# A change to a kernel

A Trainium2 kernel in Tile. Each change is traced through the code before it is run; then its result is given, and at the end why.

## The inputs

From the reference program:

~~~python
D_MODEL = 1024
BATCH = 1
SEQ = 128
DEPTH = 2
DEC_BATCH = 1
DEC_SEQ = 512
PAST_LEN = 128
GRID_W = 64
N_HEADS = 16
HEAD_DIM = D_MODEL // N_HEADS
D_RNN = D_MODEL // 2
RNN_HEADS = 8
RNN_BLOCK = D_RNN // RNN_HEADS
CONV_W = 4
D_FOURIER = D_MODEL // 2
FOURIER_GROUPS = 4
FOURIER_CH = D_FOURIER // FOURIER_GROUPS
D_IN_EVEN = 2 * D_RNN + D_FOURIER
D_OUT_EVEN = D_RNN + D_FOURIER
D_FF = 4 * D_MODEL
NA_ROWS = 8
NA_COLS = 16
C_SCALE = 8.0
N_EVEN = (DEPTH + 1) // 2
N_ODD = DEPTH // 2
ALPHA = (2 * DEPTH) ** 0.25
BETA = (8 * DEPTH) ** -0.25
LN_EPS = 1e-5
kernel_name = "hybrid_diffusion_rglru_fnet_natten_step"
~~~

The reference program's inputs, by name, type and shape:

~~~text
x_prompt: float32 [1, 128, 1024]
x_sample: float32 [1, 512, 1024]
c: float32 [1, 1024]
state_lru: float32 [1, 1, 2, 512]
cache_k: float32 [1, 1, 16, 128, 64]
cache_v: float32 [1, 1, 16, 128, 64]
c_ctx: float32 [1024]
ada_w: float32 [2, 1024, 6144]
ada_b: float32 [2, 6144]
ln1_g: float32 [2, 1024]
ln1_b: float32 [2, 1024]
ln2_g: float32 [2, 1024]
ln2_b: float32 [2, 1024]
w1: float32 [2, 1024, 4096]
b1: float32 [2, 4096]
w2: float32 [2, 4096, 1024]
b2: float32 [2, 1024]
e_w_in: float32 [1, 1024, 1536]
e_b_in: float32 [1, 1536]
e_conv_w: float32 [1, 4, 512]
e_conv_b: float32 [1, 512]
e_w_r: float32 [1, 2, 8, 64, 64]
e_b_r: float32 [1, 2, 512]
e_w_i: float32 [1, 2, 8, 64, 64]
e_b_i: float32 [1, 2, 512]
e_lam: float32 [1, 2, 512]
e_w_out: float32 [1, 1024, 1024]
e_b_out: float32 [1, 1024]
o_w_qkv: float32 [1, 1024, 3072]
o_b_qkv: float32 [1, 3072]
o_rpb: float32 [1, 16, 15, 31]
o_w_out: float32 [1, 1024, 1024]
o_b_out: float32 [1, 1024]
~~~

## The kernel

This version passes the check below. Parts that the changes do not touch are left out, as marked.

~~~python
import math
from contextlib import ExitStack
import numpy as np
import concourse.bass as bass
import concourse.tile as tile
from concourse import mybir
F32 = mybir.dt.float32
F32R = mybir.dt.float32r
AF = mybir.ActivationFunctionType
OP = mybir.AluOpType
PSUM = bass.MemoryType.PSUM
DRAM = bass.MemoryType.DRAM
D = 1024
TS = 512
TP = 128
T = TS + TP
NT = 5
DR = 512
DFF = 4096
NFB = 4
H = 16
HD = 64
GA = 384
GB = T - GA
ALPHA = 4.0 ** 0.25
EPS = 1e-5
CSCALE = 8.0
MASKED = -1e30
LN_ACT = 2
TAIL_POS = 2
PUMP_POS = 0
HT_PRI = 0
LEAD = 3
GC = 3
ADA_FIN = 2
X_FIRST = 3
W_AT = (2, 0, 0)
W_BY = (3, 3, 3, 3)
ADA_MLP = 2
PLAIN = 6
EARLY_P = (0, 1)
EARLY = 4
LN_HI = "pool"
LN_LO = ("dve", "dve")
PC_C = 0
PC_BIN = 16
PC_CW = 24
PC_CB = 40
PC_BR = 44
PC_BI = 52
PC_LAM = 60
PC_ST = 68
PC_B1 = 76
PC_BQ = 140
PC_BK = 148
PC_ADA = 156
PC_N = 172
(V_BOUT, V_LN1G0, V_LN1B0, V_LN2G0, V_LN2B0, V_B20, V_BV, V_BO, V_LN1G1, V_LN1B1, V_LN2G1, V_LN2B1, V_B21,
 V_BFOUR) = range(14)
def stream_plan():
    u = []
    u += [("in", m) for m in range(4)]
    u += [("gate", 0)]
    u += [("four", k) for k in range(4)]
# ... lines 65 to 80 left out
class Slots:
    def __init__(self, pool, tag, n):
        self.pool, self.tag, self.count = pool, tag, 0
        self.free = list(range(n))
    def get(self, shape, dtype=F32, last=False):
        i = self.free.pop(-1 if last else 0)
        self.count += 1
        t = self.pool.tile(shape, dtype, name=f"{self.tag}{i}_{self.count}", tag=f"{self.tag}{i}", bufs=1)
        return Slot(self, i, t)
class Slot:
    def __init__(self, mgr, i, t):
        self.mgr, self.i, self.t = mgr, i, t
    def done(self):
        assert self.i is not None
        self.mgr.free.append(self.i)
        self.i = None
class Half:
    def __init__(self, slot, i, left):
        self.slot, self.t, self.left = slot, slot.t[:, i], left
    def done(self):
        self.left.pop()
        if not self.left:
            self.slot.done()
class Kern:
    AHEAD = 2
    def __init__(self, ctx, nc, tc, a):
        self.nc, self.tc, self.a = nc, tc, a
        sb = ctx.enter_context(tc.tile_pool(name="sb", bufs=1))
        ps = ctx.enter_context(tc.tile_pool(name="ps", bufs=1, space=PSUM))
        dr = ctx.enter_context(tc.tile_pool(name="dr", bufs=1, space=DRAM))
        self.sb = sb
        self.R = Slots(sb, "R", 6)
        self.raw = Slots(sb, "raw", 3)
        self.sp = Slots(sb, "sp", 4)
        self.vec = Slots(sb, "vec", 4)
        self.n = Slots(sb, "n", 6)
        self.acc = Slots(sb, "acc", 1)
        self.bank = Slots(ps, "bank", 8)
        self.small_i = 0
        self.gscr = dr.tile([2, 2, 2, D], F32, name="gscr")
        self.xscr = dr.tile([NT, 128, D], F32, name="xscr")
        self.xsum = [[dr.tile([128, 512], F32, name=f"xsum{t}_{n}") for n in range(2)] for t in range(NT)]
        self.plan = stream_plan()
        self.pos = 0
        self.dma_pos = 0
        self.split_pos = 0
        self.sub = 0
        self.raws = []
        self.ready = []
        self.seen = 0
        self.extra = []
        self.ada_every = 0
        self.ada_done = set()
    def small(self, shape, dtype=F32, bufs=4, tag="sm"):
        self.small_i += 1
        return self.sb.tile(shape, dtype, name=f"{tag}_{self.small_i}", tag=tag, bufs=bufs)
    def psum(self, shape=None):
        return self.bank.get(shape or [128, 512])
    @staticmethod
    def paired(key):
        return key[0] == "w1" and key[2] >= PLAIN
    def split_unit(self, s, src, cols):
        self.nc.scalar.activation(s.t[:, 0, :cols], src[:, :cols], AF.Copy)
        self.nc.vector.tensor_tensor(out=s.t[:, 1, :cols], in0=src[:, :cols],
                                     in1=s.t[:, 0, :cols].bitcast(F32), op=OP.subtract)
    def pump(self):
        while self.raws:
            key = self.plan[self.split_pos] if self.split_pos < len(self.plan) else None
            pair = self.paired(key)
            if len(self.ready) >= (3 if pair else self.AHEAD) or not (self.sp.free or self.extra):
                break
            if pair and self.sub == 0 and len(self.raws) < 2:
                break
            s = self.sp.get([128, 2, 1024], F32R) if self.sp.free else self.extra.pop(0)
            if pair:
                self.split_pair(s)
            else:
# ... lines 158 to 161 left out
                self.split_pos += 1
            self.ready.append(s)
            self.fetch()
        self.fetch()
    def split_pair(self, s):
        nc = self.nc
        r = self.raws
        if self.sub == 0:
            r0, r1 = r[0].t, r[1].t
            self.sums = [self.vec.get([128, 1024]) for _ in range(2)]
            s1, s2 = (self.sums[0].t[:, i * 512:(i + 1) * 512] for i in range(2))
            s3, s4 = (self.sums[1].t[:, i * 512:(i + 1) * 512] for i in range(2))
            self.split_unit(s, r0, 1024)
            nc.gpsimd.tensor_tensor(out=s1, in0=r1[:, :512], in1=r1[:, 512:], op=OP.add)
            nc.gpsimd.tensor_tensor(out=s2, in0=s1, in1=r0[:, :512], op=OP.subtract)
            nc.gpsimd.tensor_tensor(out=s3, in0=r0[:, :512], in1=r1[:, :512], op=OP.subtract)
            nc.gpsimd.tensor_tensor(out=s4, in0=r0[:, 512:], in1=s2, op=OP.subtract)
            r.pop(0).done()
        elif self.sub < 3:
            self.split_unit(s, self.sums[self.sub - 1].t, 1024)
            self.sums[self.sub - 1].done()
        else:
            self.split_unit(s, r[0].t[:, 512:], 512)
# ... lines 185 to 187 left out
    def next_sub(self):
        if not self.ready:
            self.pump()
        s = self.ready.pop(0)
        self.pump()
        return s
    def add_extra(self):
        if self.raws:
            r = self.R.get([128, 2, 2, 1024], F32R)
            left = [0, 0]
            self.extra = [Half(r, i, left) for i in range(2)]
            self.pump()
    def fetch(self, n=8):
        while self.raw.free and self.dma_pos < len(self.plan) and n > 0:
            n -= 1
            r = self.raw.get([128, 1024])
            cols = 384 if self.plan[self.dma_pos] == ("dft", 2) else 1024
            self.nc.sync.dma_start(out=r.t[:, :cols], in_=self.a["wts"][self.dma_pos][:, :cols])
            self.raws.append(r)
            self.dma_pos += 1
    def next(self, key):
        self.seen += 1
        for _ in range(self.ada_every):
            next(self.ada, None)
        assert self.plan[self.pos] == key, (self.plan[self.pos], key)
        self.pos += 1
        if not self.ready:
            self.pump()
        s = self.ready.pop(0)
        self.pump()
        return s
    def mm(self, out, lhsT, rhs, start, stop):
        self.nc.tensor.matmul(out, lhsT, rhs, start=start, stop=stop)
    def ws_steps(self, key, src, groups, nk=8):
        s = self.next(key)
        outs = [self.psum() for _ in groups]
        for k in range(nk):
            wh, wl = s.t[:, 0, k * 128:(k + 1) * 128], s.t[:, 1, k * 128:(k + 1) * 128]
            hi, lo = src(k)
            for (c0, c1), o in zip(groups, outs):
                self.mm(o.t[:, :c1 - c0], wh, hi[:, c0:c1], k == 0, False)
                self.mm(o.t[:, :c1 - c0], wh, lo[:, c0:c1], False, False)
            for (c0, c1), o in zip(groups, outs):
                self.mm(o.t[:, :c1 - c0], wl, hi[:, c0:c1], False, k == nk - 1)
            if k < nk - 1:
                yield None
        s.done()
        yield outs
    def ws(self, key, src, groups=((0, GA), (GA, T)), nk=8):
        for r in self.ws_steps(key, src, groups, nk):
            pass
        return r
    def ws_part(self, key, src, g, prev):
        s = self.next(key) if prev is None else prev[0]
        o = self.psum()
        v = o.t[:, :g[1] - g[0]]
        for k in range(8):
            wh, wl = s.t[:, 0, k * 128:(k + 1) * 128], s.t[:, 1, k * 128:(k + 1) * 128]
            hi, lo = src(k)
            self.mm(v, wh, hi[:, g[0]:g[1]], k == 0, False)
            self.mm(v, wh, lo[:, g[0]:g[1]], False, False)
            self.mm(v, wl, hi[:, g[0]:g[1]], False, k == 7)
        if prev is None:
            return s, o
        s.done()
        return [prev[1], o]
    def tok_mm(self, o, s, kk, k, src, t, start, stop):
        hi, lo = src(k)
        wh, wl = s.t[:, 0, kk * 512:(kk + 1) * 512], s.t[:, 1, kk * 512:(kk + 1) * 512]
        c = slice(t * 128, (t + 1) * 128)
        self.mm(o, hi[:, c], wh, start, False)
        self.mm(o, hi[:, c], wl, False, False)
        self.mm(o, lo[:, c], wh, False, stop)
    def tok_k_outer(self, keys, ks, src, tiles=range(NT)):
        outs = {}
        last = len(keys) - 1
        for i, key in enumerate(keys):
            s = self.next(key)
            for t in tiles:
                if i == 0:
                    outs[t] = self.psum()
                for kk in range(2):
                    self.tok_mm(outs[t].t, s, kk, ks[i] * 2 + kk, src, t, i == 0 and kk == 0,
                                i == last and kk == 1)
            s.done()
        return outs
    def units_all(self, keys):
        return [self.next(k) for k in keys]
    def load_vec(self, i, n=D):
        v = self.vec.get([128, 1024])
        src = self.a["vecs"]
        self.nc.sync.dma_start(out=v.t[:, :n], in_=bass.AP(tensor=src.tensor, offset=src.offset + i * D,
                                                           ap=[[0, 128], [1, n]]))
        return v
    def load_gates(self, l, which):
        g = []
        for cond in range(2):
            v = self.vec.get([128, 1024])
            self.nc.sync.dma_start(out=v.t[:, :D], in_=self.gscr[l, which, cond:cond + 1, :].to_broadcast([128, D]))
            g.append(v)
        return g
    def split_to(self, hi, lo, src, eng="act", lo_eng="dve"):
        if eng == "act":
            self.nc.scalar.activation(hi, src, AF.Copy)
        else:
            self.nc.gpsimd.tensor_scalar(hi, src, 1.0, 0.0, op0=OP.mult, op1=OP.add)
        (self.nc.vector if lo_eng == "dve" else self.nc.gpsimd).tensor_tensor(
            out=lo, in0=src, in1=hi.bitcast(F32), op=OP.subtract)
    def rstd(self, src, gran=512):
        nc = self.nc
        st = self.small([128, 2, 6], tag="bn", bufs=3)
        for i in range(2):
            nc.vector.bn_stats(st[:, i, :], src[:, i * 512:(i + 1) * 512])
        mv = self.small([128, 2], tag="mv", bufs=4)
        nc.vector.bn_aggr(mv, st)
        rs = self.small([128, 2], tag="rs", bufs=4)
        nc.vector.tensor_scalar(rs[:, 0:1], mv[:, 1:2], EPS, None, op0=OP.add)
        nc.gpsimd.tensor_tensor(out=rs[:, 1:2], in0=rs[:, 0:1], in1=self.mhalf, op=OP.pow)
        return mv[:, 0:1], rs[:, 1:2]
    def ada_setup(self):
        nc = self.nc
        s = self.small([128, 8, 32], tag="cx", bufs=2)
        nc.vector.memset(s, 0.0)
        nc.scalar.activation(s[:, :, 0:2], self.pack[:, PC_C:PC_C + 16].rearrange("p (k c) -> p k c", c=2), AF.Silu)
        self.s = s
        self.mod = [self.sb.tile([128, 4, 2, 8], F32, name=f"mod{l}", tag=f"mod{l}") for l in range(2)]
    def ada_load(self, l, g, k, half, dst):
        c0 = g * 2048 + half * 1024
        self.nc.sync.dma_start(out=dst, in_=self.a["ada_w"][l, k * 128:(k + 1) * 128, c0:c0 + 1024])
    def ada_mm(self, bank, k, half, w):
        for q in range(2):
            g = half * 2 + q
            self.mm(bank[g * 32:(g + 1) * 32, :], self.s[:, k, :], w[:, q * 512:(q + 1) * 512], k == 0, k == 7)
    def ada_finish(self, l, g, bank):
# ... lines 322 to 330 left out
        for part in range(2):
            g0 = 2 * part
            dst = {(0, 0): 0, (0, 1): 1, (1, 1): 2, (2, 0): 3}.get((g, part))
            if dst is None:
                which = 0 if g == 1 else 1
                for gg in range(2):
                    nc.gpsimd.dma_start(
                        out=self.gscr[l, which, :, gg * 512:(gg + 1) * 512],
                        in_=row[(g0 + gg) * 32:(g0 + gg) * 32 + 2, :])
# ... lines 340 to 343 left out
            v = tr.t.rearrange("p (j r) -> p r j", j=4)
            for cond in range(2):
                for gg in range(2):
                    nc.vector.tensor_scalar(self.mod[l][:, dst, cond, gg * 4:gg * 4 + 4],
                                            v[:, (g0 + gg) * 32 + cond, :], float(dst % 2), None, op0=OP.add)
            tr.done()
        ab.done()
    def ada_gen(self, groups):
# ... lines 352 to 354 left out
        def fill():
            nonlocal i
            while i < len(todo) and len(q) < 2:
                w = self.n.get([128, 1024], last=i >= 2)
                self.ada_load(*todo[i], w.t)
                q.append(w)
                i += 1
        fill()
        yield
        bank = fin = prev = None
        for l, g, k, half in todo:
# ... lines 366 to 371 left out
            if k == 7 and half == 1:
                fin = self.ada_finish(l, g, bank)
                next(fin)
            if half == 1:
                yield
                if k == ADA_FIN and fin is not None:
                    next(fin, None)
                    fin = None
                    self.ada_done.add(prev)
            if k == 7:
                prev = (l, g)
        if fin is not None:
            next(fin, None)
            self.ada_done.add(prev)
    def ada_sum_gen(self, l):
        nc = self.nc
        todo = [(p, k) for p in range(6) for k in range(8)]
        q = []
        i = 0
        def fill():
            nonlocal i
            while i < len(todo) and len(q) < 2:
                w = self.n.get([128, 1024], last=i >= 2)
                p, k = todo[i]
                nc.sync.dma_start(out=w.t, in_=self.a["ada_w"][l, k * 128:(k + 1) * 128, p * 1024:(p + 1) * 1024])
                q.append(w)
                i += 1
        fill()
        yield
        acc = fin = None
        for p, k in todo:
            if fin is not None:
                next(fin, None)
            w = q.pop(0)
            if k == 0:
                acc = self.acc.get([128, 2, 1024])
            f = [self.s[:, k, cond:cond + 1] for cond in range(2)]
            if k == 0:
                nc.vector.tensor_scalar(acc.t[:, 0, :], w.t, f[0], None, op0=OP.mult)
                nc.scalar.activation(acc.t[:, 1, :], w.t, AF.Copy, scale=f[1])
            else:
                nc.vector.scalar_tensor_tensor(acc.t[:, 0, :], w.t, f[0], acc.t[:, 0, :], op0=OP.mult, op1=OP.add)
                nc.scalar.activation(w.t, w.t, AF.Copy, scale=f[1])
                nc.gpsimd.tensor_tensor(out=acc.t[:, 1, :], in0=acc.t[:, 1, :], in1=w.t, op=OP.add)
            w.done()
            fill()
            if k == 7:
                fin = self.ada_sum_finish(l, p, acc)
            yield
        for _ in fin:
            yield
    def ada_sum_finish(self, l, p, acc):
        nc = self.nc
        ab = self.n.get([128, 1024])
        b = self.a["ada_b"]
        for cond in range(2):
            nc.sync.dma_start(out=ab.t[cond * 64:(cond + 1) * 64, :512], in_=bass.AP(
                tensor=b.tensor, offset=b.offset + l * 6144 + p * 1024, ap=[[512, 2], [0, 32], [1, 512]]))
        bank = self.psum()
        for cond in range(2):
            for hf in range(2):
                g = cond * 2 + hf
                self.mm(bank.t[g * 32:(g + 1) * 32, :], self.ones, acc.t[:, cond, hf * 512:(hf + 1) * 512], True, True)
        acc.done()
        row = ab.t[:, 512:1024]
        nc.vector.tensor_tensor(out=row, in0=bank.t, in1=ab.t[:, :512], op=OP.add)
        bank.done()
        yield
        dst = {0: 0, 1: 1, 3: 2, 4: 3}.get(p)
        if dst is None:
            for cond in range(2):
                for hf in range(2):
                    g = cond * 2 + hf
                    nc.gpsimd.dma_start(out=self.gscr[l, p // 3, cond:cond + 1, hf * 512:(hf + 1) * 512],
                                        in_=row[g * 32:g * 32 + 1, :])
        else:
# ... lines 448 to 450 left out
            v = tr.t.rearrange("p (j r) -> p r j", j=4)
            for cond in range(2):
                for hf in range(2):
                    nc.vector.tensor_scalar(self.mod[l][:, dst, cond, hf * 4:hf * 4 + 4],
                                            v[:, (cond * 2 + hf) * 32, :], float(dst % 2), None, op0=OP.add)
            tr.done()
        ab.done()
        if p == 5:
            self.ada_done |= {(l, 1), (l, 2)}
    def ada_flush(self, l):
        while not {(l, 1), (l, 2)} <= self.ada_done:
            next(self.ada, None)
    def evac_gated(self, o, x, t, n, gates, sums=None):
        nc = self.nc
        c = slice(n * 512, (n + 1) * 512)
        tmp = self.n.get([128, 1024])
        nc.vector.tensor_tensor(out=tmp.t[:, :512], in0=o.t, in1=gates[t // 4].t[:, c], op=OP.mult)
        o.done()
        if sums is None:
            nc.gpsimd.tensor_tensor(out=x[:, t, c], in0=x[:, t, c], in1=tmp.t[:, :512], op=OP.add)
        else:
            nc.vector.scalar_tensor_tensor(x[:, t, c], tmp.t[:, :512], 1.0, x[:, t, c], op0=OP.mult, op1=OP.add,
                                           accum_out=sums[:, n:n + 1])
        tmp.done()
    def make_base(self, x, gates, bias, tmp_done=None):
        nc = self.nc
        for cond in range(2):
            gb = self.n.get([128, 1024])
            nc.gpsimd.tensor_tensor(out=gb.t, in0=gates[cond].t[:, :D], in1=bias.t[:, :D], op=OP.mult)
            for t in (range(4) if cond == 0 else range(4, 5)):
                nc.vector.scalar_tensor_tensor(x[:, t, :], x[:, t, :], ALPHA, gb.t, op0=OP.mult, op1=OP.add)
            gb.done()
    def ln_var(self, src, m):
        nc = self.nc
        nc.scalar.activation(self.junk, src, AF.Square, bias=m[:, 2:3], accum_out=m[:, 4:5])
        nc.vector.tensor_scalar(m[:, 5:6], m[:, 4:5], 1.0 / D, EPS, op0=OP.mult, op1=OP.add)
        nc.gpsimd.tensor_tensor(out=m[:, 3:4], in0=m[:, 5:6], in1=self.mhalf, op=OP.pow)
    def ln_tail(self, x, t, m, gv, bv, keep):
        nc = self.nc
# ... lines 490 to 505 left out
    def ln_norm(self, src):
        nc = self.nc
        mu, rs = self.rstd(src)
        nb = self.small([128, 1], tag="nb", bufs=4)
        nc.vector.scalar_tensor_tensor(nb, mu, -1.0, rs, op0=OP.mult, op1=OP.mult)
        n = self.n.get([128, 1024])
        nc.scalar.activation(n.t, src, AF.Identity, bias=nb, scale=rs)
        return n
    def ln_to_hT(self, n, t, l, which, hT):
        with self.tc.high_priority(HT_PRI):
            self.ln_to_hT_(n, t, l, which, hT)
    def ln_to_hT_(self, n, t, l, which, hT):
        nc = self.nc
        cond = t // 4
# ... lines 520 to 541 left out
    def chunks(regs):
        return lambda k: (regs[k // 4].t[:, k % 4, 0, :], regs[k // 4].t[:, k % 4, 1, :])
    def start(self):
        nc, a = self.nc, self.a
        self.pack = self.sb.tile([128, PC_N], F32, name="pack", tag="pack")
        self.ident = self.sb.tile([128, 128], F32, name="ident", tag="ident")
        self.mhalf = self.sb.tile([128, 1], F32, name="mhalf", tag="mhalf")
        nc.vector.memset(self.mhalf, -0.5)
        self.ones = self.sb.tile([128, 32], F32, name="ones", tag="ones")
        nc.vector.memset(self.ones, 1.0)
        self.junk = self.sb.tile([128, D], mybir.dt.bfloat16, name="junk", tag="junk")
        self.sel = self.sb.tile([128, 4], F32, name="sel", tag="sel")
# ... lines 554 to 558 left out
        def load_x(t):
            nc.sync.dma_start(out=x.t[:, t, :], in_=a["x0"][t * 128:(t + 1) * 128, :])
        def load_q(q):
            for i in range(q * 4, q * 4 + 4):
                nc.sync.dma_start(out=ws[i], in_=a["ada0"][i])
# ... lines 564 to 624 left out
        hT = [self.R.get([128, 4, 2, T], F32R)]
        outs = [[self.psum(), self.psum()] for _ in range(3)]
        first = []
        def prod(i, c, h):
            wh = first[i].t[:, 0, c * 128:(c + 1) * 128]
            wl = first[i].t[:, 1, c * 128:(c + 1) * 128]
            for (c0, c1), o in zip(((0, GA), (GA, T)), outs[i]):
                v = o.t[:, :c1 - c0]
                self.mm(v, wh, h[:, 0, c0:c1], c == 0, False)
                self.mm(v, wh, h[:, 1, c0:c1], False, False)
            for (c0, c1), o in zip(((0, GA), (GA, T)), outs[i]):
                self.mm(o.t[:, :c1 - c0], wl, h[:, 0, c0:c1], False, c == 7)
# ... lines 637 to 667 left out
    def conv(self, outs, cc, xc, xhl):
        nc = self.nc
        p = self.pack
        xp = self.n.get([128, 1024])
        b = p[:, PC_BIN + cc:PC_BIN + cc + 1]
        for c0, c1 in ((0, 2), (514, 518), (646, 647)):
            nc.gpsimd.memset(xp.t[:, c0:c1], 0.0)
        nc.scalar.activation(xp.t[:, 2:2 + GA], outs[0].t[:, :GA], AF.Identity, bias=b)
        nc.scalar.activation(xp.t[:, 2 + GA:2 + TS], outs[1].t[:, :TS - GA], AF.Identity, bias=b)
        nc.scalar.activation(xp.t[:, 518:646], outs[1].t[:, TS - GA:GB], AF.Identity, bias=b)
        for o in outs:
            o.done()
        w = [p[:, PC_CW + cc * 4 + k:PC_CW + cc * 4 + k + 1] for k in range(4)]
        cb = p[:, PC_CB + cc:PC_CB + cc + 1]
        for o0, i0, n in ((0, 0, TS), (TS, 516, TP)):
            d = xc[:, o0:o0 + n]
            nc.vector.tensor_scalar(d, xp.t[:, i0:i0 + n], w[0], cb, op0=OP.mult, op1=OP.add)
            for k in range(1, 4):
                nc.vector.scalar_tensor_tensor(d, xp.t[:, i0 + k:i0 + k + n], w[k], d, op0=OP.mult, op1=OP.add)
        xp.done()
        self.split_to(xhl[:, 0, :], xhl[:, 1, :], xc)
# ... lines 689 to 708 left out
    def rg(self, hf, RI, A, XC):
        nc = self.nc
        js = [(d, c2, d * 2 + c2, d * 4 + hf * 2 + c2) for c2 in range(2) for d in range(2)]
        for d, c2, j, col in js:
            r = RI[:, j, 0, :]
            nc.gpsimd.tensor_tensor(out=RI[:, j, 1, :], in0=RI[:, j, 1, :], in1=XC[:, hf * 2 + c2, :], op=OP.mult)
            nc.scalar.activation(A[j], r, AF.Exp, scale=self.nsp8[:, col:col + 1])
            nc.scalar.activation(r, r, AF.Tanh, scale=self.sp8[:, col:col + 1])
            a2 = self.n.get([128, 1024])
            nc.scalar.activation(a2.t[:, :T], A[j], AF.Square)
            nc.vector.scalar_tensor_tensor(r, a2.t[:, :T], 1.0, r, op0=OP.add, op1=OP.mult)
            a2.done()
        for d, c2, j, col in js:
# ... lines 722 to 733 left out
            fin = T - 1 if d == 0 else TS
            nc.gpsimd.tensor_copy(self.newst[:, col:col + 1], h[:, fin:fin + 1])
            if d == 1:
                nc.gpsimd.tensor_tensor(out=XC[:, hf * 2 + c2, :], in0=RI[:, c2, 1, :], in1=h, op=OP.add)
    def softplus_consts(self):
        nc = self.nc
        lam = self.pack[:, PC_LAM:PC_LAM + 8]
        w = self.sb.tile([128, 7, 8], F32, name="spw", tag="spw")
        e, s, s2, q, p, self.sp8, self.nsp8 = (w[:, i, :] for i in range(7))
        nc.vector.tensor_scalar(q, lam, -1.0, None, op0=OP.mult)
        nc.vector.tensor_tensor(out=q, in0=q, in1=lam, op=OP.min)
        nc.scalar.activation(e, q, AF.Exp)
        nc.vector.tensor_scalar(s, e, 2.0, None, op0=OP.add)
        nc.vector.reciprocal(s, s)
        nc.vector.tensor_tensor(out=s, in0=s, in1=e, op=OP.mult)
        nc.vector.tensor_tensor(out=s2, in0=s, in1=s, op=OP.mult)
        nc.vector.tensor_scalar(p, s2, 1.0 / 17, 1.0 / 15, op0=OP.mult, op1=OP.add)
        for c in (13, 11, 9, 7, 5, 3, 1):
            nc.vector.tensor_tensor(out=p, in0=p, in1=s2, op=OP.mult)
            nc.vector.tensor_scalar(p, p, 1.0 / c, None, op0=OP.add)
        nc.vector.tensor_tensor(out=p, in0=p, in1=s, op=OP.mult)
        nc.vector.tensor_scalar(q, lam, -1.0, 0.0, op0=OP.mult, op1=OP.max)
        nc.vector.scalar_tensor_tensor(p, p, 2.0, q, op0=OP.mult, op1=OP.add)
        nc.vector.tensor_scalar(self.sp8, p, CSCALE, None, op0=OP.mult)
        nc.vector.tensor_scalar(self.nsp8, p, -CSCALE, None, op0=OP.mult)
    def to_grid(self, hi, lo, full):
        def perm(v):
            return v[:, :TS].rearrange("p (r u c) -> p u r c", r=8, u=8)
        def flat(v):
            return v[:, :TS].rearrange("p (u r c) -> p u r c", r=8, u=8)
        self.split_to(flat(hi), flat(lo), perm(full))
        self.split_to(hi[:, TS:], lo[:, TS:], full[:, TS:])
    def even_mixer(self, hT, first):
        nc = self.nc
        src = self.chunks(hT)
        self.newst = self.sb.tile([128, 8], F32, name="newst", tag="newst")
        XCG = self.R.get([128, 2, 4, T])
        XC, XG = XCG.t[:, 0], XCG.t[:, 1]
        xh = self.R.get([128, 4, 2, T], F32R)
        self.softplus_consts()
        self.ada_every = 1
        for cc in range(3):
            self.conv(first[cc], cc, XC[:, cc, :], xh.t[:, cc])
        outs = self.ws(("in", 3), src)
        self.conv(outs, 3, XC[:, 3, :], xh.t[:, 3])
        A = [self.vec.get([128, 1024]) for _ in range(4)]
        Av = [v.t[:, :T] for v in A]
        RI = self.R.get([128, 4, 2, T])
        self.gates_mm(0, xh.t[:, 0:2], RI.t)
        self.rg(0, RI.t, Av, XC)
        RI.done()
        gb = self.n.get([128, 1024])
        vecs = self.a["vecs"]
        nc.sync.dma_start(out=gb.t[:, :512], in_=bass.AP(tensor=vecs.tensor, offset=vecs.offset + V_BFOUR * D,
                                                         ap=[[0, 128], [1, 512]]))
        U = self.R.get([128, NT, 2, 512], F32R)
        outs = self.tok_k_outer([("four", k) for k in range(4)], range(4), src)
        for t in range(NT):
            f = self.n.get([128, 1024])
            nc.vector.tensor_tensor(out=f.t[:, :512], in0=outs[t].t, in1=gb.t[:, :512], op=OP.add)
            outs[t].done()
            self.split_to(U.t[:, t, 0, :], U.t[:, t, 1, :], f.t[:, :512], eng="pool")
            f.done()
        gb.done()
        RI = self.R.get([128, 4, 2, T])
# ... lines 799 to 804 left out
        def gate_chunk(cc):
            outs = self.ws(("in", 4 + cc), src)
            b = self.pack[:, PC_BIN + 4 + cc:PC_BIN + 5 + cc]
            for (c0, c1), o in zip(((0, GA), (GA, T)), outs):
                nc.scalar.activation(XG[:, cc, c0:c1], o.t[:, :c1 - c0], AF.Identity, bias=b)
                o.done()
        for cc in range(GC):
            gate_chunk(cc)
        UT = self.R.get([128, 4, 2, T], F32R)
# ... lines 814 to 824 left out
        for s in d:
            s.done()
        d = self.next(("dft", 2))
        w = d.t
        for cc in range(4):
# ... lines 830 to 843 left out
        YA = self.R.get([128, 4, 2, T], F32R)
# ... lines 845 to 853 left out
        gates = self.load_gates(0, 0)
# ... lines 855 to 860 left out
    def yb_out(self, UT, d):
# ... lines 862 to 865 left out
        for cc in range(4):
            A, B = self.psum(), self.psum()
# ... lines 868 to 890 left out
        d.done()
    def tail_first(self, key, ks, src, outs, first=NT):
        self.add_extra()
        u = [self.next(key(0, ks[0]))]
        for i in range(2):
            if i == 1:
                u.append(self.next(key(0, ks[1])))
            for t in range(first):
                if i == 0:
                    outs[t] = self.psum()
                for kk in range(2):
                    self.tok_mm(outs[t].t, u[i], kk, ks[i] * 2 + kk, src, t, i == 0 and kk == 0, False)
                yield
            if first == NT:
                u[i].done()
        for t in range(first, NT):
            outs[t] = self.psum()
            for i in range(2):
                for kk in range(2):
                    self.tok_mm(outs[t].t, u[i], kk, ks[i] * 2 + kk, src, t, i == 0 and kk == 0, False)
                if t == NT - 1:
                    u[i].done()
                yield
    def tail(self, key, ks, src, x, gates, vg, vb, l, which, hT, fill, outs=None):
        if outs is None:
            outs = {}
            for _ in self.tail_first(key, ks, src, outs):
                pass
        units = [(n, k, self.next(key(n, k))) for n, k in [(0, ks[2]), (0, ks[3])] + [(1, k) for k in ks]]
        pend = []
        for t in range(NT):
            sums = self.small([128, 8], tag="ln", bufs=12)
            o = outs[t]
            for i, (n, k, s) in enumerate(units):
                if i == 2:
                    o = self.psum()
                for kk in range(2):
                    self.tok_mm(o.t, s, kk, k * 2 + kk, src, t, i == 2 and kk == 0, i in (1, 5) and kk == 1)
                if t == NT - 1:
                    s.done()
                    if PUMP_POS == 0:
                        self.pump()
                if i in (1, 5):
                    self.evac_gated(o, x, t, n, gates, sums)
                if i == TAIL_POS and len(pend) == 2:
                    self.ln_to_hT(pend[0][0], pend[0][1], l, which, hT)
                    pend.pop(0)
            w = self.ln_tail(x, t, sums, vg, vb, hT is not None)
            self.pump()
            if hT is not None:
                pend.append((w, t))
            else:
                fill(t)
        return [(lambda p=p: self.ln_to_hT(p[0], p[1], l, which, hT)) for p in pend]
    def mlp_evac(self, outs, l, m, dst):
        nc = self.nc
        b = self.pack[:, PC_B1 + l * 32 + m:PC_B1 + l * 32 + m + 1]
        f = self.n.get([128, 1024])
        v = f.t[:, :T]
        for (c0, c1), o in zip(((0, GA), (GA, T)), outs):
            nc.scalar.activation(v[:, c0:c1], o.t[:, :c1 - c0], AF.Identity, bias=b)
            o.done()
        nc.vector.scalar_tensor_tensor(v, v, 0.0, v, op0=OP.max, op1=OP.mult)
        self.split_to(dst[:, 0, :], dst[:, 1, :], v)
        f.done()
    HT = T // 2
    def block_mm(self, s, off, B, c0):
        o = self.psum()
        v = o.t[:, :self.HT]
        for c in range(4):
            w = slice(off + c * 128, off + (c + 1) * 128)
            hi, lo = B.t[:, c, 0, c0:c0 + self.HT], B.t[:, c, 1, c0:c0 + self.HT]
            self.mm(v, s.t[:, 0, w], hi, c == 0, False)
            self.mm(v, s.t[:, 0, w], lo, False, False)
            self.mm(v, s.t[:, 1, w], hi, False, c == 3)
        return o, v
    def token_sums(self, hT):
        nc = self.nc
        H2 = self.HT
        T12, T34 = (self.R.get([128, 4, 2, T], F32R) for _ in range(2))
        def full(i, j, g):
            f = self.n.get([128, 1024])
            v = f.t[:, :2 * H2].rearrange("p (c q) -> p c q", c=2)
            hi, lo = (hT[i].t[:, 2 * g:2 * g + 2, w, j * H2:(j + 1) * H2].bitcast(F32) for w in range(2))
            nc.gpsimd.tensor_tensor(out=v, in0=hi, in1=lo, op=OP.add)
            return f, v
        def put(dst, j, g, v):
            hi, lo = (dst.t[:, 2 * g:2 * g + 2, w, j * H2:(j + 1) * H2] for w in range(2))
            self.split_to(hi, lo, v)
        for g in range(2):
            fa, a = full(0, 1, g)
            fb, t1 = full(0, 0, g)
            nc.vector.tensor_tensor(out=t1, in0=a, in1=t1, op=OP.subtract)
            put(T12, 0, g, t1)
            fc, t2 = full(1, 1, g)
            nc.vector.tensor_tensor(out=a, in0=t2, in1=a, op=OP.subtract)
            put(T34, 0, g, a)
            fa.done()
            nc.vector.tensor_tensor(out=t2, in0=t2, in1=t1, op=OP.subtract)
            put(T12, 1, g, t2)
            fb.done()
            fd, t4 = full(1, 0, g)
            nc.vector.tensor_tensor(out=t4, in0=t2, in1=t4, op=OP.subtract)
            put(T34, 1, g, t4)
            fc.done()
            fd.done()
        return T12, T34
    def w1_pair(self, l, m, hT, sums, dst):
        nc = self.nc
        H2 = self.HT
        T12, T34 = sums
        b = [self.pack[:, PC_B1 + l * 32 + m + i:PC_B1 + l * 32 + m + i + 1] for i in range(2)]
        f = [self.n.get([128, 1024]) for _ in range(2)]
        c11, c12, t1 = (f[0].t[:, i * H2:(i + 1) * H2] for i in range(3))
        c21, c22, u2 = (f[1].t[:, i * H2:(i + 1) * H2] for i in range(3))
        assert self.plan[self.pos][0] == "w1" and self.plan[self.pos][1:] == (l, m), self.plan[self.pos]
        self.pos += 2
        stt, tt = nc.vector.scalar_tensor_tensor, nc.vector.tensor_tensor
        def out(i):
            v = f[i].t[:, :T]
            nc.vector.scalar_tensor_tensor(v, v, 0.0, v, op0=OP.max, op1=OP.mult)
            self.split_to(dst[i][:, 0, :], dst[i][:, 1, :], v, lo_eng=("dve", "pool")[i])
            f[i].done()
        s = self.next_sub()
        o, p = self.block_mm(s, 0, hT[0], 0)
        nc.scalar.activation(t1, p, AF.Copy)
        o.done()
        o, p = self.block_mm(s, 512, hT[1], 0)
        stt(c11, p, b[0], t1, op0=OP.add, op1=OP.add)
        o.done()
        s.done()
        s = self.next_sub()
        o, p = self.block_mm(s, 512, T12, H2)
        tt(out=u2, in0=p, in1=t1, op=OP.add)
        o.done()
        o5, p5 = self.block_mm(s, 0, T12, 0)
        tt(out=c12, in0=p5, in1=u2, op=OP.add)
        s.done()
        s = self.next_sub()
        o, p = self.block_mm(s, 0, T34, 0)
        stt(c21, p, b[1], u2, op0=OP.add, op1=OP.add)
        o.done()
        tt(out=c22, in0=p5, in1=c21, op=OP.add)
        o5.done()
        o, p = self.block_mm(s, 512, hT[1], H2)
        stt(c12, p, b[0], c12, op0=OP.add, op1=OP.add)
        o.done()
        s.done()
        s = self.next_sub()
        out(0)
        o, p = self.block_mm(s, 0, T34, H2)
        tt(out=c21, in0=c21, in1=p, op=OP.subtract)
        o.done()
        s.done()
        self.pump()
        out(1)
    def evac_sum(self, o, t, n, gates):
        nc = self.nc
        tmp = self.n.get([128, 1024])
        nc.vector.tensor_tensor(out=tmp.t[:, :512], in0=o.t, in1=gates[t // 4].t[:, n * 512:(n + 1) * 512], op=OP.mult)
        o.done()
        nc.gpsimd.dma_start(out=self.xsum[t][n], in_=tmp.t[:, :512], accum_op=OP.add)
        tmp.done()
    def mlp(self, l, x, hT, pending, ln2, nxt_hT, out_cb):
        nc = self.nc
        src = self.chunks(hT)
        gates = sums = None
        self.ada_every = 0
        for b in range(NFB):
            h1 = [self.R.get([128, 4, 2, T], F32R)]
            early = {}
            if b == 0:
                for m in range(EARLY):
                    early[m] = self.ws_part(("w1", l, m), src, (0, GA), None)
                    for i in range(2):
                        if m == EARLY_P[i]:
                            pending[i]()
                gates = self.load_gates(l, 1)
                b2 = self.load_vec(V_B20 if l == 0 else V_B21)
                sums = self.token_sums(hT)
                self.make_base(x.t, gates, b2)
                b2.done()
                for t in range(NT):
                    for n in range(2):
                        nc.sync.dma_start(out=self.xsum[t][n], in_=x.t[:, t, n * 512:(n + 1) * 512])
                x.done()
                if l == 0:
                    self.ada = self.ada_sum_gen(1)
                    next(self.ada)
            h1.append(self.R.get([128, 4, 2, T], F32R))
            hs = self.chunks(h1)
            m = 0
            while m < 8:
                if self.paired(("w1", l, b * 8 + m)):
                    self.w1_pair(l, b * 8 + m, hT, sums, [h1[(m + i) // 4].t[:, (m + i) % 4] for i in range(2)])
                    m += 2
                    continue
                if m in early:
                    outs = self.ws_part(None, src, (GA, T), early[m])
                else:
                    outs = self.ws(("w1", l, b * 8 + m), src)
                self.mlp_evac(outs, l, b * 8 + m, h1[m // 4].t[:, m % 4])
                m += 1
            if b < NFB - 1:
                self.ada_every = ADA_MLP if l == 0 else 0
                for n in range(2):
                    outs = self.tok_k_outer([("w2", l, b, n, k) for k in range(4)], range(4), hs)
                    for t in range(NT):
                        self.evac_sum(outs[t], t, n, gates)
                self.ada_every = 0
            else:
                for r in [*hT, *sums]:
                    r.done()
                x = self.R.get([128, NT, D])
                for t in range(NT):
                    for n in range(2):
                        nc.sync.dma_start(out=x.t[:, t, n * 512:(n + 1) * 512], in_=self.xsum[t][n])
                vg, vb = self.load_vec(ln2[0]), self.load_vec(ln2[1])
                if l == 0:
                    self.ada_flush(1)
                new = [self.R.get([128, 4, 2, T], F32R) for _ in range(2)] if nxt_hT else None
                pend = self.tail(lambda n, k: ("w2", l, b, n, k), range(4), hs, x.t, gates, vg, vb, l + 1, 0, new,
                                 out_cb and (lambda t: out_cb(x, t)))
                vg.done()
                vb.done()
                for g in gates:
                    g.done()
            for r in h1:
                r.done()
        return new, pend, x
    KEY0 = (0, 64, 192, 256)
    OWN = (0, 64, 192, 256)
    NBR = (128, 320, 320, 128)
    CTX = (256, 192, 64, 0)
    BIAS = (((0, 256, 512), (256, 384, 192)), ((0, 320, 0), (320, 384, 448)),
            ((0, 64, 0), (64, 384, 192)), ((0, 128, 192), (128, 384, 768)))
    def vproj(self, hf, src, V, bv):
        nc = self.nc
        units = self.units_all([("v", hf, k) for k in range(4)])
        for t in range(NT):
            o = self.psum()
            for k in range(4):
                for kk in range(2):
                    self.tok_mm(o.t, units[k], kk, k * 2 + kk, src, t, k == 0 and kk == 0, k == 3 and kk == 1)
                if t == NT - 1:
                    units[k].done()
            nc.vector.tensor_tensor(out=V.t[:, t * 512:(t + 1) * 512], in0=o.t, in1=bv.t[:, hf * 512:(hf + 1) * 512],
                                    op=OP.add)
            o.done()
            yield
        for i, b in ((0, 1), (1, 2)):
            dst = V.t[:, 2560 + i * 512:3072 + i * 512]
            nc.gpsimd.tensor_copy(dst[0:64, :], V.t[0:64, (b + 1) * 512:(b + 2) * 512])
            nc.gpsimd.tensor_copy(dst[64:128, :], V.t[64:128, (b - 1) * 512:b * 512])
        nc.gpsimd.dma_start(out=self.a["new_v"][8 * hf:8 * hf + 8].rearrange("h s d -> s h d"),
                            in_=V.t[:, 4 * 512:5 * 512].rearrange("s (h d) -> s h d", h=8))
    def vctx_load(self, hf, V):
        self.nc.sync.dma_start(out=V.t[:, 3584:4096].rearrange("s (h d) -> s h d", h=8),
                               in_=self.a["cache_v"][8 * hf:8 * hf + 8].rearrange("h s d -> s h d"))
    def proj(self, j, src, qk, st):
        nc = self.nc
        kc = self.small([128, 2, 64], tag="kc", bufs=1)
        nc.sync.dma_start(out=kc, in_=self.a["cache_k"][2 * j:2 * j + 2].rearrange("h s d -> s h d"))
        for ty, key in enumerate(("q", "k")):
            for r in self.ws_steps((key, j), src, ((0, GA), (GA, T))):
                if r is None:
                    yield
            f = self.n.get([128, 1024])
            v = f.t[:, :T]
# ... lines 1160 to 1163 left out
            for (c0, c1), o in zip(((0, GA), (GA, T)), r):
                nc.scalar.activation(v[:, c0:c1], o.t[:, :c1 - c0], AF.Identity, bias=b, scale=sc)
                o.done()
            if ty == 0:
# ... lines 1168 to 1185 left out
    def attention(self, qks, st, V, oT, filler, steps):
        nc = self.nc
        S = {}
        rpb = {}
        def load_rpb(j, h):
            if j < 8:
                rpb[j, h] = self.vec.get([128, 1024])
                nc.sync.dma_start(out=rpb[j, h].t, in_=self.a["rpb"][2 * j + h])
# ... lines 1194 to 1223 left out
        def stage2(j, b):
            for h in range(2):
                p, m, n = S[j, b, h]
                nc.vector.reciprocal(m[:, 5:6], m[:, 4:5])
                if b in (1, 2):
                    nc.gpsimd.tensor_scalar(p.t[:, 384:448], p.t[:, 0:64], m[:, 5:6], 1.0, op0=OP.mult, op1=OP.mult)
                nc.gpsimd.tensor_scalar(p.t[:, :n], p.t[:, :n], m[:, 5:6], 1.0, op0=OP.mult, op1=OP.mult)
# ... lines 1231 to 1277 left out
        done = total = 0
# ... lines 1279 to 1299 left out
        for _ in range(2):
# ... lines 1301 to 1304 left out
    def odd_mixer(self, x, hT, pending):
        nc = self.nc
        src = self.chunks(hT)
        self.bq8 = self.sb.tile([128, 8], F32, name="bq8", tag="bq8")
        nc.vector.tensor_scalar(self.bq8, self.pack[:, PC_BQ:PC_BQ + 8], 0.125, None, op0=OP.mult)
        gates = self.load_gates(1, 0)
# ... lines 1311 to 1318 left out
        V = self.R.get([128, 5120])
        self.vctx_load(0, V)
        for t, _ in enumerate(self.vproj(0, src, V, bv)):
            if t in (1, 2):
                pending[t - 1]()
        QK = self.R.get([128, 2, 2, 2, T], F32R)
# ... lines 1325 to 1342 left out
        def filler():
            next(gen, None)
        for _ in range(16 + LEAD):
# ... lines 1346 to 1350 left out
        for _ in gen:
# ... lines 1352 to 1354 left out
        gates = self.load_gates(1, 0)
# ... lines 1356 to 1358 left out
        hT, first = self.start()
        x, gates, ys, ysrc = self.even_mixer(hT, first)
        vg, vb = self.load_vec(V_LN1G0), self.load_vec(V_LN1B0)
        self.ada_flush(0)
        hT = [self.R.get([128, 4, 2, T], F32R) for _ in range(2)]
# ... lines 1364 to 1368 left out
        hT, pend, x = self.mlp(0, x, hT, pend, (V_LN2G0, V_LN2B0), True, None)
        x, gates, oT, outs = self.odd_mixer(x, hT, pend)
        vg, vb = self.load_vec(V_LN1G1), self.load_vec(V_LN1B1)
        osrc = self.chunks(oT)
        hT = [self.R.get([128, 4, 2, T], F32R) for _ in range(2)]
# ... lines 1374 to 1379 left out
        def out_cb(x, t):
            nc.sync.dma_start(out=self.a["y"][t * 128:(t + 1) * 128, :], in_=x.t[:, t, :])
        self.mlp(1, x, hT, pend, (V_LN2G1, V_LN2B1), False, out_cb)
def _grid_order(x):
    return x.reshape(8, 8, 8, -1).transpose(1, 0, 2, 3).reshape(512, -1)
def _from_grid(x):
    return x.reshape(8, 8, 8, -1).transpose(1, 0, 2, 3).reshape(512, -1)
# ... lines 1387 to 1402 left out
    def block(b, u0):
        p = np.arange(128)
        qc = (2 * b + p // 64) * 8 + p % 8
        qr = (p % 64) // 8
        s = np.arange(256)
        kc = (u0 + s // 64) * 8 + s % 8
        kr = (s % 64) // 8
        start = np.clip(qc - 8, 0, 48)
        ok = (kc[None] >= start[:, None]) & (kc[None] < start[:, None] + 16)
        off = (kr[None] - qr[:, None] + 7) * 31 + np.clip(kc[None] - qc[:, None] + 15, 0, 30)
        return np.where(ok, off, 15 * 31)
# ... lines 1414 to 1416 left out
def _rows(w, m):
    return w[:, m * 128:(m + 1) * 128].reshape(8, 128, 128).transpose(1, 0, 2).reshape(128, 1024)
def _mov(w, n, k):
    return w[k * 256:(k + 1) * 256, n * 512:(n + 1) * 512].reshape(2, 128, 512).transpose(1, 0, 2).reshape(128, 1024)
# ... lines 1421 to 1458 left out
    def col(v):
        return v.reshape(-1, 128).T
# ... lines 1461 to 1486 left out
OUTS = {"y": (T, D), "new_lru": (128, 8), "new_k": (H, TP, HD), "new_v": (H, TP, HD)}
def collect(r):
    y = r["y"]
    return (y[TS:][None], _from_grid(y[:TS])[None], r["new_lru"].T.reshape(1, 1, 2, DR),
            r["new_k"][None, None], r["new_v"][None, None])
def build(nc, tc, a):
    with ExitStack() as ctx:
        k = Kern(ctx, nc, tc, a)
        k.run()
def kernel(**inputs):
# ... lines 1497 to 1501 left out
    for name, v in layout(inputs).items():
        v = np.ascontiguousarray(v)
        arrays[f"in_{name}_dram"] = v
        a[name] = nc.dram_tensor(f"in_{name}_dram", v.shape, mybir.dt.from_np(v.dtype), kind="ExternalInput").ap()
    for name, shape in OUTS.items():
        a[name] = nc.dram_tensor(f"out_{name}_dram", shape, F32, kind="ExternalOutput").ap()
# ... lines 1508 to 1512 left out
~~~

## The check

Each version is built for the chip and then run in the instruction-level simulator with its race detector on. The run must end, and the outputs must be finite and agree with the reference within bounds. A version can fail by a data race, a semaphore race, a deadlock, NaN or inf, wrong values, a read of memory that it has not written, or a refusal by the build. The simulator fills memory that was never written with NaN and refuses most reads of bytes that still belong to an earlier tile. Tile gives a tile its slot at its first write; tiles of one tag take their slots in the order in which the code first writes them, while other ready work may be reordered; a deadlock over slots is found when the kernel is built.

## Change 1, to the kernel above

~~~diff
--- before.py
+++ after.py
@@ -36,10 +36,12 @@
 X_FIRST = 3
 W_AT = (2, 0, 0)
 W_BY = (3, 3, 3, 3)
-ADA_MLP = 2
-PLAIN = 6
+ADA_W1 = 2.0
+ADA_W2 = (1.0, 1.75, 1.75)
+PLAIN = 8
 EARLY_P = (0, 1)
 EARLY = 4
+X_OUT = 3
 LN_HI = "pool"
 LN_LO = ("dve", "dve")
 PC_C = 0
@@ -129,7 +131,8 @@
         self.ready = []
         self.seen = 0
         self.extra = []
-        self.ada_every = 0
+        self.ada_rate = self.ada_due = 0.0
+        self.side = None
         self.ada_done = set()
     def small(self, shape, dtype=F32, bufs=4, tag="sm"):
         self.small_i += 1
@@ -207,8 +210,12 @@
             self.dma_pos += 1
     def next(self, key):
         self.seen += 1
-        for _ in range(self.ada_every):
+        self.ada_due += self.ada_rate
+        while self.ada_due >= 1.0:
+            self.ada_due -= 1.0
             next(self.ada, None)
+        if self.side is not None:
+            next(self.side, None)
         assert self.plan[self.pos] == key, (self.plan[self.pos], key)
         self.pos += 1
         if not self.ready:
@@ -408,11 +415,11 @@
             f = [self.s[:, k, cond:cond + 1] for cond in range(2)]
             if k == 0:
                 nc.vector.tensor_scalar(acc.t[:, 0, :], w.t, f[0], None, op0=OP.mult)
-                nc.scalar.activation(acc.t[:, 1, :], w.t, AF.Copy, scale=f[1])
+                nc.vector.tensor_scalar(acc.t[:, 1, :], w.t, f[1], None, op0=OP.mult)
             else:
-                nc.vector.scalar_tensor_tensor(acc.t[:, 0, :], w.t, f[0], acc.t[:, 0, :], op0=OP.mult, op1=OP.add)
-                nc.scalar.activation(w.t, w.t, AF.Copy, scale=f[1])
-                nc.gpsimd.tensor_tensor(out=acc.t[:, 1, :], in0=acc.t[:, 1, :], in1=w.t, op=OP.add)
+                for cond in range(2):
+                    nc.vector.scalar_tensor_tensor(acc.t[:, cond, :], w.t, f[cond], acc.t[:, cond, :],
+                                                   op0=OP.mult, op1=OP.add)
             w.done()
             fill()
             if k == 7:
@@ -771,7 +778,7 @@
         XC, XG = XCG.t[:, 0], XCG.t[:, 1]
         xh = self.R.get([128, 4, 2, T], F32R)
         self.softplus_consts()
-        self.ada_every = 1
+        self.ada_rate = 1.0
         for cc in range(3):
             self.conv(first[cc], cc, XC[:, cc, :], xh.t[:, cc])
         outs = self.ws(("in", 3), src)
@@ -964,37 +971,42 @@
             self.mm(v, s.t[:, 0, w], lo, False, False)
             self.mm(v, s.t[:, 1, w], hi, False, c == 3)
         return o, v
-    def token_sums(self, hT):
+    def token_sums(self, hT, sums):
         nc = self.nc
         H2 = self.HT
-        T12, T34 = (self.R.get([128, 4, 2, T], F32R) for _ in range(2))
+        sums.append(self.R.get([128, 4, 2, T], F32R))
         def full(i, j, g):
             f = self.n.get([128, 1024])
             v = f.t[:, :2 * H2].rearrange("p (c q) -> p c q", c=2)
             hi, lo = (hT[i].t[:, 2 * g:2 * g + 2, w, j * H2:(j + 1) * H2].bitcast(F32) for w in range(2))
             nc.gpsimd.tensor_tensor(out=v, in0=hi, in1=lo, op=OP.add)
             return f, v
-        def put(dst, j, g, v):
-            hi, lo = (dst.t[:, 2 * g:2 * g + 2, w, j * H2:(j + 1) * H2] for w in range(2))
+        def put(i, j, g, v):
+            if i == len(sums):
+                sums.append(self.R.get([128, 4, 2, T], F32R))
+            hi, lo = (sums[i].t[:, 2 * g:2 * g + 2, w, j * H2:(j + 1) * H2] for w in range(2))
             self.split_to(hi, lo, v)
         for g in range(2):
             fa, a = full(0, 1, g)
             fb, t1 = full(0, 0, g)
             nc.vector.tensor_tensor(out=t1, in0=a, in1=t1, op=OP.subtract)
-            put(T12, 0, g, t1)
+            put(0, 0, g, t1)
+            yield
             fc, t2 = full(1, 1, g)
             nc.vector.tensor_tensor(out=a, in0=t2, in1=a, op=OP.subtract)
-            put(T34, 0, g, a)
+            put(1, 0, g, a)
             fa.done()
+            yield
             nc.vector.tensor_tensor(out=t2, in0=t2, in1=t1, op=OP.subtract)
-            put(T12, 1, g, t2)
+            put(0, 1, g, t2)
             fb.done()
             fd, t4 = full(1, 0, g)
+            yield
             nc.vector.tensor_tensor(out=t4, in0=t2, in1=t4, op=OP.subtract)
-            put(T34, 1, g, t4)
+            put(1, 1, g, t4)
             fc.done()
             fd.done()
-        return T12, T34
+            yield
     def w1_pair(self, l, m, hT, sums, dst):
         nc = self.nc
         H2 = self.HT
@@ -1008,7 +1020,11 @@
         stt, tt = nc.vector.scalar_tensor_tensor, nc.vector.tensor_tensor
         def out(i):
             v = f[i].t[:, :T]
-            nc.vector.scalar_tensor_tensor(v, v, 0.0, v, op0=OP.max, op1=OP.mult)
+            if i == 0:
+                nc.scalar.activation(v, v, AF.Relu)
+                nc.scalar.activation(v, v, AF.Square)
+            else:
+                nc.vector.scalar_tensor_tensor(v, v, 0.0, v, op0=OP.max, op1=OP.mult)
             self.split_to(dst[i][:, 0, :], dst[i][:, 1, :], v, lo_eng=("dve", "pool")[i])
             f[i].done()
         s = self.next_sub()
@@ -1054,8 +1070,9 @@
     def mlp(self, l, x, hT, pending, ln2, nxt_hT, out_cb):
         nc = self.nc
         src = self.chunks(hT)
-        gates = sums = None
-        self.ada_every = 0
+        gates = None
+        sums = []
+        self.ada_rate = self.ada_due = 0.0
         for b in range(NFB):
             h1 = [self.R.get([128, 4, 2, T], F32R)]
             early = {}
@@ -1067,16 +1084,12 @@
                             pending[i]()
                 gates = self.load_gates(l, 1)
                 b2 = self.load_vec(V_B20 if l == 0 else V_B21)
-                sums = self.token_sums(hT)
                 self.make_base(x.t, gates, b2)
                 b2.done()
-                for t in range(NT):
-                    for n in range(2):
-                        nc.sync.dma_start(out=self.xsum[t][n], in_=x.t[:, t, n * 512:(n + 1) * 512])
-                x.done()
                 if l == 0:
                     self.ada = self.ada_sum_gen(1)
                     next(self.ada)
+                    self.ada_rate = ADA_W1
             h1.append(self.R.get([128, 4, 2, T], F32R))
             hs = self.chunks(h1)
             m = 0
@@ -1090,14 +1103,25 @@
                 else:
                     outs = self.ws(("w1", l, b * 8 + m), src)
                 self.mlp_evac(outs, l, b * 8 + m, h1[m // 4].t[:, m % 4])
+                if m == X_OUT:
+                    for t in range(NT):
+                        for n in range(2):
+                            nc.sync.dma_start(out=self.xsum[t][n], in_=x.t[:, t, n * 512:(n + 1) * 512])
+                    x.done()
                 m += 1
             if b < NFB - 1:
-                self.ada_every = ADA_MLP if l == 0 else 0
+                self.ada_rate = ADA_W2[b] if l == 0 else 0.0
+                if b == 0:
+                    self.side = self.token_sums(hT, sums)
                 for n in range(2):
                     outs = self.tok_k_outer([("w2", l, b, n, k) for k in range(4)], range(4), hs)
                     for t in range(NT):
                         self.evac_sum(outs[t], t, n, gates)
-                self.ada_every = 0
+                self.ada_rate = 0.0
+                if b == 0:
+                    for _ in self.side:
+                        pass
+                    self.side = None
             else:
                 for r in [*hT, *sums]:
                     r.done()
~~~

### Trace

1. The diff, hunk by hunk.
- Constants: `PLAIN` goes 6 to 8, `ADA_MLP` is replaced by `ADA_W1` and `ADA_W2`, and `X_OUT = 3` is new.
- `Kern.__init__`: `ada_rate`, `ada_due` and `side` replace `ada_every`.
- `next`: a fractional ada budget, then one step of `side`.
- `ada_sum_gen`: the cond-1 accumulation moves from ScalarE plus GpSimd to VectorE (tags `n`, `acc`).
- `even_mixer`: `ada_rate = 1.0`.
- `token_sums`: becomes a generator and takes its `R` slots lazily (tags `R`, `n`).
- `w1_pair.out(0)`: Relu then Square on ScalarE, in place.
- `mlp`: token sums move to block 0's w2 phase. The `x` store and `x.done()` move to after m = 3. Rates are set per phase.

2. `PLAIN = 8`. `paired` is `key[0] == "w1" and key[2] >= PLAIN`. For b = 0, m = 0..7 all are plain. For b = 1, m = 8..15 gives four pairs, likewise b = 2 and b = 3. The step of two starts on an even m, so no pair straddles a block. Does `w1_pair` then see `sums` before it is filled? The first pair is in b = 1, and step 4 shows the list filled by the end of b = 0. `stream_plan`, `layout` and parts of `pump` and `split_pair` are left out, so whether the host data follows `PLAIN` is not visible; both constants are even.
   The split runs ahead: `split_pair` takes two `vec` slots, possibly during w2 of b = 0. By then `vec` holds the two gates only, because `b2.done()` has run; 2 + 2 = 4 of 4 fits.

3. `R` slots (six). On entry to `mlp`: hT 2, x 1. `h1[0]` makes 4, and `h1.append` makes 5, with x still held. The old order held hT 2, x, h1[0] and two sums at that point, which is 6, so the new peak there is lower. After m = 3, `x.done()` brings it to 4. In w2 the first `next` runs `sums.append(self.R.get(...))` to 5, and the second step's `put(1, 0, g, a)` finds `i == len(sums)` and takes the sixth. In b = 1 the two h1 slots were released and taken again: 6. In b = 3, `for r in [*hT, *sums]` frees four, then x and two `new` bring it to 5, and `add_extra` inside `tail` can take the last. No `pop` from an empty list occurs.

4. `token_sums` as a generator. Each g has four yields, so eight in all. W2 of b = 0 makes 2 × 4 = 8 calls of `next`, each stepping `side` once. Call 1 writes T12 half g = 0, j = 0; call 2 writes T34; calls 3 and 4 write the j = 1 halves; calls 5..8 repeat for g = 1. The later `for _ in self.side: pass` drains what is left. Is every byte that `w1_pair` reads written? `put` covers chunks 2g..2g+1, both hi and lo, columns j·320..(j+1)·320: 4 chunks × 640 columns, all of it. The index order is right: call 1 uses index 0, already appended, and call 2 appends index 1.
   The held tiles keep their values over the yields. `t1` in fb is read by `put(0, 0...)`, then by the subtract into t2, before `fb.done()`. `a` in fa is last used in `put(1, 0...)`, then `fa.done()`. `t2` in fc is read into t4 before `fc.done()`. Each done follows the last use.

5. `n` slots (six), the tightest pool, since two generators now hold slots together. `ada_sum_gen` holds two weights at each yield, and a third, `ab`, between the two steps of `ada_sum_finish`. `token_sums` holds two at its first three yields, with a peak of three when `fc` is taken beside fa and fb. Can the sum pass six? The bound is 3 + 3 = 6, with no other holder inside `next`. In `evac_sum` it is 3 + 2 + 1 = 6. Both fit.
   The real schedule is looser. W1 of b = 0 calls `next` with rate 2.0 only at m = 4..7, because `ws_part` with `prev` set skips it: 8 steps, p = 0, k = 0..7. Call 1 of w2 is step 9 and takes `ab`: 3 + 2 = 5. Call 2 finishes it, then the side peak is 3: 5. Step 16 ends p = 1 at call 8. For `w1_pair` in b = 1, f takes 2 beside the queue's 2.

6. Ada budget and banks. After b = 0 there are 16 steps. `1.75 * 8 = 14` is exact in binary, so 30 after b = 1 and 44 after b = 2. The remainder goes to `ada_flush(1)`, which loops until `(l, 1), (l, 2)` are in `ada_done`; `if p == 5:` adds them, after p = 5's second step, which `for _ in fin` reaches. So the loop ends. Rate is 0 from then on and for l = 1, and `next` asks nothing of an unset `self.ada` while the rate is 0.
   PSUM: `tok_k_outer` holds five banks during `next`, and ada takes one for the sum. The transpose lines are left out, but `bank.done()` precedes the yield, so a `tr` bank would come after it: about six of eight. In w1, `ws_steps` calls `next` before its own two banks, and the four early banks are gone by m = 4.
   `acc` has one slot: `acc.done()` is in `finish`'s first step, run by `next(fin, None)` before `self.acc.get` at k = 0.

7. The VectorE accumulation. At k = 0, `nc.vector.tensor_scalar(acc.t[:, 1, :], w.t, f[1], ...)` writes the whole cond-1 half before `scalar_tensor_tensor` reads it. Operands are SBUF fp32 with a [128, 1] scalar, the form the cond-0 line already has. `w` is no longer scaled in place, so the second cond reads the raw weight, which is what it needs. Same-engine chaining through acc is a real hazard: the Trainium skill states that VectorE's pipeline flush does not make a read after write safe without a semaphore. Here both accesses are of tracked tiles, and Tile emits those waits.

8. `out(0)`: Relu then Square equals max(v, 0)·v. The view is `f[0].t[:, :T]` with T = 640, exactly c11 and c12 (2 × 320). Both were completed: c12's last write is the `stt` in the third sub, before `out(0)`. ScalarE takes SBUF fp32 in place, and the Trainium skill lists both functions among its activations, with the back end placing any table load. The following `split_to` reads the squared v.

9. The moved `x` store. Does `if m == X_OUT` fire more than once? In b ≥ 1 the paired branch ends in `continue`, so it fires only at b = 0, m = 3, once per layer. `make_base` updated x before it, and pending normalisations ran in the early loop. The ten stores write `xsum[t][n]`; the first `evac_sum` accumulating DMA on those tiles comes in w2. Different queues are not ordered by issue, and the Trainium skill warns that an accumulating DMA beside another access can lose data unless the earlier one's semaphore is awaited. `xsum` are pool tiles, so that write-after-write is tracked and waited on. The read back in b = 3 follows in the same way.

10. Slot waits as a cycle? `T12` and `T34` take slots whose old owners had `done()` called earlier in the code, with all their accesses earlier. The held n tiles wait on nothing later than themselves. Sync's ada loads may wait for an n slot in front of weight loads, but its release depends on earlier steps only. No backward edge is found.

11. Weighing. No printed line gives a fault. The riskiest new access is the pair of interleaved generators on tag `n`, closed by the bound 3 + 3 = 6 against `Slots(sb, "n", 6)`; next comes the delayed `x` store before the accumulating DMAs, closed by tracking of `self.xsum[t][n]`. What remains is the unseen `layout` and `stream_plan` with `PLAIN = 8`. The forecast is that the version passes.

Verdict before the run: it passes the check (chance of passing: 87 in 100).

### Result

The version passed the check.

## Why change 1 passed

A near version produced NaN or inf:

~~~text
NonfiniteError: gscr_63 has 131072 nan elements, 100%
~~~

From that version to this one:

~~~diff
--- before.py
+++ after.py
@@ -779,5 +779,5 @@
         xh = self.R.get([128, 4, 2, T], F32R)
         self.softplus_consts()
-        self.ada_every = 1
+        self.ada_rate = 1.0
         for cc in range(3):
             self.conv(first[cc], cc, XC[:, cc, :], xh.t[:, cc])
~~~

The easiest place to break was the rename of the ada counter. `next` now does `self.ada_due += self.ada_rate`, and `__init__` sets `self.ada_rate = self.ada_due = 0.0`. So `even_mixer` must set the new name, and `self.ada_rate = 1.0` does. Each `next` call there then advances the generator that writes `gscr`.

The near version differs only in keeping `self.ada_every = 1`. No printed line of the changed `next` reads that attribute, and assigning it raises no error. The rate stays 0.0, so weight fetches never step the generator. `even_mixer` calls `self.load_gates(0, 0)`, while `self.ada_flush(0)` stands only after `even_mixer` returns, so it comes too late.

The message fits: `gscr_63 has 131072 nan elements, 100%`, and 128 × 1024 = 131072 is one `to_broadcast([128, D])` read in `load_gates`. The reading instruction is not named; `load_gates(0, 0)` is likely. Memory never written is NaN in the simulator, by the check's statement. Tile cannot order a read after a write that the code places later.

The kernel before the change was protected because its `next` read `ada_every`.

On a chip. No chip run of this version is shown, and a pass in the simulator leaves that open.

The trace in hindsight. The forecast was right. 16 + 14 + 14 = 44 ada steps, six `R` slots, and 3 + 3 = 6 `n` slots recount. The decisive spot was passed over: step 1 lists `ada_rate = 1.0` in `even_mixer`, but no later step asks whether that rate fills `gscr` before `load_gates(0, 0)`. Step 6 counts only the layer 1 generator, and step 11 ranks the `n` slots riskiest. The pass settles step 2's doubt about the unseen `layout` and `stream_plan` with `PLAIN = 8`, and step 6's transpose bank, as far as the simulator goes.

To carry over. When a counter that drives a background generator is renamed, check every assignment of the old name, and check that the generator still writes each buffer earlier in the code than its first read.
